# A change to a kernel

A Trainium2 kernel in Tile for eight cores. Each change is traced through the code before it is run; then its result is given, and at the end why.

## The inputs

From the reference program:

~~~python
D_MODEL = 1024
BATCH = 1
SEQ = 1024
DEPTH = 1
N_META = 16
ROPE_THETA = 500000.0
NORM_EPS = 1e-5
DA_HEADS = 8
DA_HEAD_DIM = 64
DA_V_DIM = 2 * DA_HEAD_DIM
DA_QK_WIDTH = DA_HEADS * 2 * DA_HEAD_DIM
DA_WIDTH = DA_HEADS * DA_V_DIM
DA_ROT_DIM = DA_HEAD_DIM // 4
Q_BLOCK = 128
GLA_HEADS = 4
GLA_KEY_DIM = D_MODEL // 2
GLA_VAL_DIM = D_MODEL
GLA_DK = GLA_KEY_DIM // GLA_HEADS
GLA_DV = GLA_VAL_DIM // GLA_HEADS
GLA_GATE_RANK = 16
GLA_GATE_NORMALIZER = 16.0
GLA_CHUNK = 64
IN_SPLITS = (DA_QK_WIDTH, DA_QK_WIDTH, DA_WIDTH, DA_WIDTH,
             GLA_KEY_DIM, GLA_KEY_DIM, GLA_VAL_DIM, GLA_VAL_DIM,
             GLA_GATE_RANK,
             D_MODEL, D_MODEL)
W_IN_COLS = 4 * 1024 + 512 + 512 + 1024 + 1024 + 16 + 2 * 1024
kernel_name = "hybrid_diffattn_gla_gated_block"
_drawn_inputs = setup_float32
def setup_float32(seed: int = 0) -> dict:
    key = jax.random.key(0)
    ks = jax.random.split(key, 17)
    f32 = jnp.float32
    n = lambda k, shape, s: jax.random.normal(k, shape, f32) * s
    return {
        "x": n(ks[0], (BATCH, SEQ, D_MODEL), 1.0),
        "meta_tokens": n(ks[1], (N_META, D_MODEL), 1.0),
        "norm_w": 1.0 + n(ks[2], (DEPTH, D_MODEL), 0.02),
        "w_in": n(ks[3], (DEPTH, D_MODEL, W_IN_COLS), D_MODEL ** -0.5),
        "lam_q1": n(ks[4], (DEPTH, DA_HEAD_DIM), 0.1),
        "lam_k1": n(ks[5], (DEPTH, DA_HEAD_DIM), 0.1),
        "lam_q2": n(ks[6], (DEPTH, DA_HEAD_DIM), 0.1),
        "lam_k2": n(ks[7], (DEPTH, DA_HEAD_DIM), 0.1),
        "da_subln_w": 1.0 + n(ks[8], (DEPTH, DA_V_DIM), 0.02),
        "gla_gate_w2": n(ks[9], (DEPTH, GLA_GATE_RANK, GLA_KEY_DIM), GLA_GATE_RANK ** -0.5),
        "gla_gate_b": n(ks[10], (DEPTH, GLA_KEY_DIM), 0.01),
        "gla_norm_w": 1.0 + n(ks[11], (DEPTH, GLA_DV), 0.02),
        "w_branch_a": n(ks[12], (DEPTH, DA_WIDTH, D_MODEL), DA_WIDTH ** -0.5),
        "w_branch_b": n(ks[13], (DEPTH, GLA_VAL_DIM, D_MODEL), GLA_VAL_DIM ** -0.5),
        "w_out": n(ks[14], (DEPTH, D_MODEL, D_MODEL), D_MODEL ** -0.5),
        "final_norm_w": 1.0 + n(ks[15], (D_MODEL,), 0.02),
    }
def setup_float32(seed=0):
    import zlib
    import numpy as np
    out = dict(_drawn_inputs(seed))
    spreads = {}
    factors = {'norm_w': 3.398,
     'lam_k1': 7.521,
     'lam_q2': 8.0,
     'lam_k2': 3.013,
     'da_subln_w': 34.987,
     'gla_gate_b': 27.094,
     'gla_norm_w': 28.973,
     'final_norm_w': 8.178}
    for name, (base, spread) in spreads.items():
        noise = np.random.default_rng([zlib.crc32(name.encode()), seed]).standard_normal(out[name].shape)
        drawn = base * np.exp(spread * noise) if base else spread * noise
        out[name] = __import__('jax').numpy.asarray(drawn.astype(out[name].dtype))
    for name, factor in factors.items():
        out[name] = (out[name] * factor).astype(out[name].dtype)
    return out
def setup_inputs():
    return {k: jnp.asarray(v).astype(jnp.bfloat16) for k, v in setup_float32(0).items()}
~~~

## The kernel

This version passes the check below. Parts that the changes do not touch are left out, as marked.

~~~python
import math
# ... lines 2 to 7 stand in the diff
    tile_mesh_alltoall_device,
)
AF = mybir.ActivationFunctionType
ALU = mybir.AluOpType
AX = mybir.AxisListType
F32 = mybir.dt.float32
BF16 = mybir.dt.bfloat16
GROUPS = [list(range(8))]
N_META = 16
LAM_INIT = 0.8 - 0.6 * math.exp(-0.3 * 0)
EPS = 1e-5
NEG = -1.0e30
def input_shard_spec():
    return {}
def _tables():
    i = np.arange(128)
    ident = np.eye(128)
    rot = np.zeros((128, 128))
    for base in (0, 64):
        for r in range(8):
            rot[base + 8 + r, base + r] = -1.0
            rot[base + r, base + 8 + r] = 1.0
    causal = np.where(i[None, :] <= i[:, None], 0.0, NEG)
    base16 = ((i[:, None] // 16 == i[None, :] // 16) & (i[:, None] <= i[None, :])).astype(float)
    consts = np.concatenate([ident, rot, causal, base16], axis=1)
    half = 8
# ... lines 34 to 42 left out
    trig = np.concatenate([cos, sin], axis=1)
# ... lines 44 to 50 left out
def kernel(tc, ins, outs):
    nc = tc.nc
    PE, V, S, G, SP = nc.tensor, nc.vector, nc.scalar, nc.gpsimd, nc.sync
# ... lines 54 to 61 left out
    pid = SP.partition_id()
    gh = pid // 2
    pe_pid = PE.partition_id()
    off = PE.snap((pe_pid % 2) * 512)
    from contextlib import ExitStack
    with ExitStack() as es:
        pool = es.enter_context(tc.sbuf_pool(name="sb", bufs=1))
        work = es.enter_context(tc.sbuf_pool(name="work", bufs=2))
        p_s = es.enter_context(tc.psum_pool(name="p_s", bufs=2))
        p_m = es.enter_context(tc.psum_pool(name="p_m", bufs=2))
        p_t = es.enter_context(tc.psum_pool(name="p_t", bufs=2))
        def mm_ps(shape, dtype=F32, name="mm"):
            return p_m.tile(shape, dtype, name=name, tag="mm")
        def at_ps(shape, dtype=F32, name="at"):
            return p_t.tile(shape, dtype, name=name, tag="at")
        consts = pool.tile([128, 512], BF16, name="consts")
        S.dma_start(out=consts[:], in_=c_d[:])
        ident, rot = consts[:, 0:128], consts[:, 128:256]
        causal, base16 = consts[:, 256:384], consts[:, 384:512]
        nw_b = pool.tile([128, 8], BF16, name="nw_b")
        S.dma_start(out=nw_b[:], in_=ins["norm_w"][0].rearrange("(k p) -> p k", p=128))
        xt = [pool.tile([128, 1024], BF16, name=f"xt{i}") for i in range(8)]
        for i in range(4):
            SP.dma_start(out=xt[i][:], in_=x[i * 128 : (i + 1) * 128, :])
        def load_cols(dst, col, width):
            SP.dma_start(out=dst, in_=w_in[:, bass.ds(col, width)].rearrange("(k p) c -> p k c", p=128))
        w_aq = pool.tile([128, 8, 128], BF16, name="w_aq")
        w_ak = pool.tile([128, 8, 128], BF16, name="w_ak")
        w_vz = pool.tile([128, 8, 256], BF16, name="w_vz")
        xm = pool.tile([128, 1024], BF16, name="xm")
        G.memset(xm[:], 0.0)
# ... lines 93 to 98 left out
        load_cols(w_ak[:], 1024 + pid * 128, 128)
        SP.dma_start(out=xm[112:128, :], in_=ins["meta_tokens"][:, :])
        for base in (0, 64):
            SP.dma_start(out=trig[base : base + 16, :], in_=t_d[base : base + 16, :])
        load_cols(w_aq[:], pid * 128, 128)
        for i in range(4, 8):
            SP.dma_start(out=xt[i][:], in_=x[i * 128 : (i + 1) * 128, :])
        w_lr = pool.tile([128, 8, 128], BF16, name="w_lr")
        G.memset(w_lr[:], 0.0)
        G.dma_start(out=w_lr[:, :, 0:16], in_=w_in[:, 7168:7184].rearrange("(k p) c -> p k c", p=128))
        w2b = pool.tile([128, 128], BF16, name="w2b")
        G.memset(w2b[:], 0.0)
        SP.dma_start(out=w2b[0:16, :], in_=ins["gla_gate_w2"][0][:, bass.ds(gh * 128, 128)])
        gb_b = pool.tile([128, 1], BF16, name="gb_b")
        SP.dma_start(out=gb_b[:], in_=ins["gla_gate_b"][0][bass.ds(gh * 128, 128)].unsqueeze(1))
        load_cols(w_vz[:, :, 0:128], 2048 + pid * 128, 128)
        load_cols(w_vz[:, :, 128:256], 3072 + pid * 128, 128)
        metamask = pool.tile([128, 1], F32, name="metamask")
        G.dma_start(out=metamask[:], in_=mm_d[:])
        lamv = pool.tile([128, 4, 64], BF16, name="lamv")
        for n, nm in enumerate(("lam_q1", "lam_q2", "lam_k1", "lam_k2")):
            G.dma_start(out=lamv[:, n, :], in_=ins[nm][0].partition_broadcast(128))
        sw_b = pool.tile([128, 3], BF16, name="sw_b")
        G.dma_start(out=sw_b[:, 0:1], in_=ins["da_subln_w"][0].unsqueeze(1))
        G.dma_start(out=sw_b[:, 1:3], in_=ins["gla_norm_w"][0].rearrange("(k p) -> p k", p=128))
# ... lines 124 to 131 left out
        SP.dma_start(out=sel[:], in_=sel_d[bass.ds(pid, 1)].rearrange("o p c -> (o p) c"))
        xo = pool.tile([128, 1024], BF16, name="xo")
        for i in range(8):
            SP.dma_start(out=xo[i * 16 : (i + 1) * 16, :], in_=x[bass.ds(pid * 16 + i * 128, 16), :])
        w_a = pool.tile([128, 8, 1024], BF16, name="w_a")
        w_b = pool.tile([128, 8, 1024], BF16, name="w_b")
        w_gt = pool.tile([128, 8, 256], BF16, name="w_gt")
        load_cols(w_gt[:, :, 0:128], 7184 + pid * 128, 128)
        load_cols(w_gt[:, :, 128:256], 8208 + pid * 128, 128)
        SP.dma_start(out=w_b[:], in_=ins["w_branch_b"][0].rearrange("(k p) c -> p k c", p=128))
        SP.dma_start(out=w_a[:], in_=ins["w_branch_a"][0].rearrange("(k p) c -> p k c", p=128))
        w_o = pool.tile([128, 8, 1024], BF16, name="w_o")
        SP.dma_start(out=w_o[:], in_=ins["w_out"][0].rearrange("(k p) c -> p k c", p=128))
        fw = pool.tile([128, 1024], BF16, name="fw")
        SP.dma_start(out=fw[:], in_=ins["final_norm_w"][:].partition_broadcast(128))
        S.preload_act_table_set("natural_log_exp_and_others")
        nhalf = pool.tile([128, 8], F32, name="nhalf")
        G.memset(nhalf[:], -0.5)
# ... lines 150 to 152 left out
        V.tensor_copy(identf[:], ident)
        wps = p_s.tile([128, 1024], F32, name="s_ps", tag="s_ps")
        for _ in range(10):
            PE.matmul(wps[:, 0:512], lhsT=warm[:, 0:128], rhs=warm[:], start=True, stop=True)
        def rsqrt_mean(ss, inv_n, name):
            a = work.tile([128, 1], F32, name="rs_a", bufs=4)
            r = work.tile([128, 1], F32, name="rs_r", bufs=4)
            G.tensor_scalar(out=a[:], in0=ss, scalar1=inv_n, scalar2=EPS, op0=ALU.mult, op1=ALU.add)
            G.tensor_tensor(r[:], a[:], nhalf[:, 0:1], ALU.pow)
            return r
        uT = pool.tile([128, 8, 1040], BF16, name="uT")
        ssx = pool.tile([128, 9], F32, name="ssx")
        rst = pool.tile([128, 9], F32, name="rst")
        Rb = pool.tile([128, 1040], F32, name="Rb")
        def sumsq(src, dst, on_act):
            if on_act:
                junk = work.tile([128, 1024], BF16, name="junk", bufs=1)
                S.activation(out=junk[:], in_=src, func=AF.Square, accum_out=dst)
            else:
                junk2 = work.tile([128, 1024], BF16, name="junk2", bufs=1)
                V.scalar_tensor_tensor(out=junk2[:], in0=src, scalar=1.0, in1=src, op0=ALU.mult, op1=ALU.mult, accum_out=dst)
        def row_scale(c0, c1):
            a = work.tile([128, 4], F32, name="rsx_a")
            G.tensor_scalar(out=a[:, 0 : c1 - c0], in0=ssx[:, c0:c1], scalar1=1.0 / 1024, scalar2=EPS, op0=ALU.mult, op1=ALU.add)
            G.tensor_tensor(rst[:, c0:c1], a[:, 0 : c1 - c0], nhalf[:, 0 : c1 - c0], ALU.pow)
            rp = mm_ps([128, 512])
            for c in range(c0, c1):
                PE.transpose(rp[:, (c - c0) * 128 : (c - c0 + 1) * 128], rst[:, c : c + 1].to_broadcast([128, 128]), identf[:])
            if c0 < 8:
                S.copy(out=Rb[:, c0 * 128 : c1 * 128], in_=rp[:])
            else:
                S.copy(out=Rb[:, 1024:1040], in_=rp[:, 112:128])
        flip = [0]
        def evac_scale(dst, src, scale):
            flip[0] ^= 1
            if flip[0]:
                V.tensor_scalar(out=dst, in0=src, scalar1=scale, scalar2=None, op0=ALU.mult)
            else:
                S.activation(out=dst, in_=src, func=AF.Copy, scale=scale)
        def evac_copy(dst, src):
            flip[0] ^= 1
            if flip[0]:
                V.tensor_copy(dst, src)
            else:
                S.copy(out=dst, in_=src)
        def make_uT(hf):
            for k in range(8):
                if k % 4 == 0:
                    ps4 = p_s.tile([128, 4, 512], BF16, name="uT_ps", tag="s_ps")
                for i in range(4):
                    PE.transpose(ps4[:, k % 4, i * 128 : (i + 1) * 128], xt[4 * hf + i][:, k * 128 : (k + 1) * 128], ident)
                evac_scale(uT[:, k, hf * 512 : (hf + 1) * 512], ps4[:, k % 4, :], nw[:, k : k + 1])
# ... lines 205 to 208 left out
        kT = pool.tile([128, 1040], BF16, name="kT")
        qz = [pool.tile([128, 1024], BF16, name=f"qz{m}") for m in range(2)]
        G.memset(qz[0][:], 0.0)
        G.memset(qz[1][:], 0.0)
        def proj_rope(w, c0, n, scale, is_q):
            ps = mm_ps([128, 512])
            for k in range(8):
                PE.matmul(ps[:, 0:n], lhsT=w[:, k, :], rhs=uT[:, k, c0 : c0 + n], start=(k == 0), stop=(k == 7))
            raw = work.tile([128, 512], BF16, name="raw")
            V.scalar_tensor_tensor(out=raw[:, 0:n], in0=ps[:, 0:n], scalar=scale, in1=Rb[:, c0 : c0 + n], op0=ALU.mult, op1=ALU.mult)
            ps2 = mm_ps([128, 512])
            PE.matmul(ps2[:, 0:n], lhsT=rot, rhs=raw[:, 0:n], start=True, stop=True)
            a = work.tile([128, 512], BF16, name="rope_a")
            G.tensor_tensor(a[:, 0:n], raw[:, 0:n], cos[:, c0 : c0 + n], ALU.mult)
            b = work.tile([128, 512], BF16, name="rope_b")
            V.tensor_tensor(b[:, 0:n], ps2[:, 0:n], sin[:, c0 : c0 + n], ALU.mult)
            if is_q:
                for m in range(2):
                    r = slice(64 * m, 64 * m + 64)
                    V.tensor_tensor(qz[m][r, c0 : c0 + n], a[r, 0:n], b[r, 0:n], ALU.add)
            else:
                V.tensor_tensor(kT[:, c0 : c0 + n], a[:, 0:n], b[:, 0:n], ALU.add)
        make_uT(0)
        ps = mm_ps([128, 8, 128], BF16)
        for k in range(8):
            PE.transpose(ps[:, k, :], xm[:, k * 128 : (k + 1) * 128], ident)
        V.tensor_tensor(uT[:, :, 1024:1040], ps[:, :, 112:128], nw[:].unsqueeze(2).to_broadcast([128, 8, 16]), ALU.mult)
# ... lines 236 to 259 stand in the diff
        V.tensor_copy(Rg[:, 0:16], Rb[:, 1024:1040])
        V.tensor_copy(Rg[:, 16:528], Rb[:, bass.ds(voff, 512)])
        rg = pool.tile([128, 4], F32, name="rg")
        V.tensor_copy(rg[:], rst[:, bass.ds(vcol, 4)])
        rgh = pool.tile([128, 4], F32, name="rgh")
        V.tensor_scalar(out=rgh[:], in0=rg[:], scalar1=0.5, scalar2=None, op0=ALU.mult)
        lrT = pool.tile([128, 528], BF16, name="lrT")
        ps = p_s.tile([128, 1024], F32, name="s_ps", tag="s_ps")
        for k in range(8):
            PE.matmul(ps[:, 496:512], lhsT=w_lr[:, k, :], rhs=uT[:, k, 1024:1040], start=(k == 0), stop=(k == 7))
        for k in range(8):
            PE.matmul(ps[:, 512:1024], lhsT=w_lr[:, k, :], rhs=uT[:, k, bass.ds(off, 512)], start=(k == 0), stop=(k == 7))
        V.tensor_tensor(lrT[:], ps[:, 496:1024], Rg[:], ALU.mult)
# ... lines 273 to 278 stand in the diff
        ln_inst = S.activation(out=t_abs[:], in_=t_abs[:], func=AF.Ln, bias=1.0)
        lg = pool.tile([128, 528], F32, name="lg")
        V.tensor_scalar(out=lg[:], in0=gk_ps[:, 496:1024], scalar1=gb[:], scalar2=0.0, op0=ALU.add, op1=ALU.min)
        G.tensor_tensor(lg[:], lg[:], t_abs[:], ALU.subtract)
        ones = pool.tile([128, 528], BF16, name="ones")
# ... lines 284 to 312 stand in the diff
        zg = pool.tile([128, 4, 256], BF16, name="zg")
        ps = p_s.tile([128, 1024], F32, name="s_ps", tag="s_ps")
        for k in range(8):
            PE.matmul(ps[:, 496:512], lhsT=w_gk[:, k, :], rhs=uT[:, k, 1024:1040], start=(k == 0), stop=(k == 7))
        for k in range(8):
            PE.matmul(ps[:, 512:1024], lhsT=w_gk[:, k, :], rhs=uT[:, k, bass.ds(off, 512)], start=(k == 0), stop=(k == 7))
        V.tensor_tensor(gk[:], ps[:, 496:1024], Rg[:], ALU.mult)
        for n in range(5):
            ps = mm_ps([128, 512])
            for k in range(8):
                lhsT = uT[:, k, 912:1040] if n == 0 else uT[:, k, bass.ds(off + 128 * (n - 1), 128)]
                PE.matmul(ps[:, 0:256], lhsT=lhsT, rhs=w_g[:, k, 0:256], start=(k == 0), stop=(k == 7))
            evac_scale(vg[:, n, :], ps[:, 0:256], rmeta[:] if n == 0 else rg[:, n - 1 : n])
        ps = mm_ps([128, 512])
        for k in range(8):
            PE.matmul(ps[:], lhsT=w_gq[:, k, :], rhs=uT[:, k, bass.ds(off, 512)], start=(k == 0), stop=(k == 7))
        V.scalar_tensor_tensor(out=gq[:], in0=ps[:], scalar=128.0 ** -0.5, in1=Rg[:, 16:528], op0=ALU.mult, op1=ALU.mult)
        bm = bc[:, 0:16]
        br = bc[:, 16:528].rearrange("p (n t) -> p n t", t=128)
        bprev = bc[:, 15:527].rearrange("p (n t) -> p n t", t=128)[:, :, 0:1]
        blast = br[:, :, 127:128]
        gq3 = gq[:].rearrange("p (n t) -> p n t", t=128)
        gk3 = gk[:, 16:528].rearrange("p (n t) -> p n t", t=128)
        dif = pool.tile([128, 4, 128], F32, name="dif", tag="xt0")
        G.tensor_tensor(dif[:], br, bprev.to_broadcast([128, 4, 128]), ALU.subtract)
        eq = pool.tile([128, 4, 128], BF16, name="eq", tag="lg")
        S.activation(out=eq[:], in_=dif[:], func=AF.Exp, scale=1.0 / 16)
# ... lines 340 to 342 left out
        G.tensor_tensor(dif2[:], blast.to_broadcast([128, 4, 128]), br, ALU.subtract)
        ek = pool.tile([128, 4, 128], BF16, name="ek", tag="t_abs")
        S.activation(out=ek[:], in_=dif2[:], func=AF.Exp, scale=1.0 / 16)
        Ks = pool.tile([128, 5, 128], BF16, name="Ks")
        G.memset(Ks[:, 4, :], 0.0)
        V.tensor_tensor(Ks[:, 0:4, :], ek[:], gk3, ALU.mult)
        difm = pool.tile([128, 16], F32, name="difm")
        G.tensor_tensor(difm[:], bc[:, 15:16].to_broadcast([128, 16]), bm, ALU.subtract)
        ekm = pool.tile([128, 16], BF16, name="ekm")
        S.activation(out=ekm[:], in_=difm[:], func=AF.Exp, scale=1.0 / 16)
# ... lines 353 to 355 left out
        G.tensor_tensor(dd[:].unsqueeze(2), blast, bprev, ALU.subtract)
        S.activation(out=dcy[:], in_=dd[:], func=AF.Exp, scale=1.0 / 16)
        dst = pool.tile([128, 5], F32, name="dst")
        ds_ = pool.tile([128, 5], F32, name="ds_")
        G.tensor_tensor(ds_[:, 0:4].unsqueeze(2), bprev, bc[:, 15:16].unsqueeze(1).to_broadcast([128, 4, 1]), ALU.subtract)
        G.tensor_tensor(ds_[:, 4:5], bc[:, 527:528], bc[:, 15:16], ALU.subtract)
        S.activation(out=dst[:], in_=ds_[:], func=AF.Exp, scale=1.0 / 16)
        ps = mm_ps([128, 5, 128], BF16)
        for n in range(5):
            PE.transpose(ps[:, n, :], Ks[:, n, :], ident)
        K2 = pool.tile([128, 5, 128], BF16, name="K2")
        evac_copy(K2[:], ps[:])
        Sm = pool.tile([128, 256], F32, name="Sm")
        ps = mm_ps([128, 256])
        PE.matmul(ps[:], lhsT=K2[:, 4, :], rhs=vg[:, 0, :], start=True, stop=True)
        V.tensor_copy(Sm[:], ps[:])
        Sl = [None]
        for n in range(4):
            ps = mm_ps([128, 256])
            PE.matmul(ps[:], lhsT=K2[:, n, :], rhs=vg[:, n + 1, :], start=True, stop=True)
            sn = pool.tile([128, 256], F32, name=f"Sl{n + 1}")
            if n == 0:
                V.tensor_copy(sn[:], ps[:])
            else:
                V.scalar_tensor_tensor(out=sn[:], in0=Sl[n][:], scalar=dcy[:, n : n + 1], in1=ps[:], op0=ALU.mult, op1=ALU.add)
            Sl.append(sn)
        sfin = pool.tile([128, 256], BF16, name="sfin")
# ... lines 383 to 457 stand in the diff
        G.tensor_tensor(d16[:], b16, b16[:, :, 7:8].to_broadcast([128, 32, 16]), ALU.subtract)
        V.tensor_scalar(out=d16[:], in0=d16[:], scalar1=640.0, scalar2=-640.0, op0=ALU.min, op1=ALU.max)
        X0 = pool.tile([128, 512], BF16, name="X0", tag="ones")
        X1 = pool.tile([128, 512], BF16, name="X1", tag="lrT")
        d16f = d16[:].rearrange("p m t -> p (m t)")
        S.activation(out=X0[:], in_=d16f, func=AF.Exp, scale=1.0 / 16)
        S.activation(out=X1[:], in_=d16f, func=AF.Exp, scale=-1.0 / 16)
        V.tensor_tensor(X0[:], X0[:], gq[:], ALU.mult)
        V.tensor_tensor(X1[:], X1[:], gk[:, 16:528], ALU.mult)
        ps = mm_ps([128, 4, 128])
        for n in range(4):
            c = slice(n * 128, (n + 1) * 128)
            PE.matmul(ps[:, n, :], lhsT=X1[:, c], rhs=X0[:, c], start=True, stop=True)
        V.tensor_tensor(A[:], ps[:], base16.unsqueeze(1).to_broadcast([128, 4, 128]), ALU.mult)
        for h in (16, 32, 64):
            nb = 512 // (2 * h)
            bh = bc[:, 16:528].rearrange("p (m t) -> p m t", t=2 * h)
            ref = bh[:, :, h - 1 : h].to_broadcast([128, nb, h])
            dh = pool.tile([128, nb, 2 * h], F32, name=f"dh{h}", tag={16: "xt3", 32: "xt4", 64: "xt5"}[h])
            G.tensor_tensor(dh[:, :, 0:h], ref, bh[:, :, 0:h], ALU.subtract)
            G.tensor_tensor(dh[:, :, h:], bh[:, :, h:], ref, ALU.subtract)
            Xh = pool.tile([128, nb, 2 * h], BF16, name=f"Xh{h}")
            S.activation(out=Xh[:], in_=dh[:], func=AF.Exp, scale=1.0 / 16)
            gqh = gq[:].rearrange("p (m t) -> p m t", t=2 * h)
            gkh = gk[:, 16:528].rearrange("p (m t) -> p m t", t=2 * h)
            V.tensor_tensor(Xh[:, :, 0:h], Xh[:, :, 0:h], gkh[:, :, 0:h], ALU.mult)
            V.tensor_tensor(Xh[:, :, h:], Xh[:, :, h:], gqh[:, :, h:], ALU.mult)
            ps = mm_ps([128, 4, 64])
            per = nb // 4
            for n in range(4):
                blk = Xh[:, n * per : (n + 1) * per, :]
                PE.matmul(ps[:, n, :], lhsT=blk.rearrange("p m t -> p (m t)"), rhs=blk[:, :, h:], start=True, stop=True)
# ... lines 490 to 495 stand in the diff
                PE.matmul(ps[:, 0:256], lhsT=uT[:, k, bass.ds(off + 128 * n, 128)], rhs=w_g[:, k, 256:512], start=(k == 0), stop=(k == 7))
# ... lines 497 to 503 stand in the diff
            for hf in range(2):
                ps = mm_ps([128, 512], name="gate_ps")
                for k in range(8):
                    PE.matmul(ps[:], lhsT=w_gt[:, k, g * 128 : (g + 1) * 128], rhs=uT[:, k, hf * 512 : (hf + 1) * 512], start=(k == 0), stop=(k == 7))
                gs = work.tile([128, 512], F32, name="gs", tag="junk2", bufs=1)
                V.tensor_tensor(gs[:], ps[:], Rb[:, hf * 512 : (hf + 1) * 512], ALU.mult)
                tanh_insts.append(S.activation(
                    out=gtS[:, :, g, 4 * hf : 4 * hf + 4, :].rearrange("p r i j -> p i r j"),
                    in_=gs[:].rearrange("p (i r j) -> p i r j", i=4, r=8), func=AF.Tanh, scale=0.5))
        v_pid = V.partition_id()
        S0 = pool.tile([128, 256], F32, name="S0")
        V.tensor_scalar(out=S0[:], in0=srcv[:, bass.ds((v_pid // 2) * 2, 1), :].squeeze(1), scalar1=sel[:, 1:2], scalar2=None, op0=ALU.mult)
        V.scalar_tensor_tensor(out=S0[:], in0=Sm[:], scalar=sel[:, 0:1], in1=S0[:], op0=ALU.mult, op1=ALU.add)
        Sn = pool.tile([128, 4, 256], BF16, name="Sn", tag="w_ak")
        V.tensor_copy(Sn[:, 0, :], S0[:])
        for n in range(1, 4):
            V.scalar_tensor_tensor(out=Sn[:, n, :], in0=S0[:], scalar=dst[:, n : n + 1], in1=Sl[n][:], op0=ALU.mult, op1=ALU.add)
        og_ps = p_s.tile([128, 4, 256], F32, name="og_ps", tag="s_ps")
        ssg = pool.tile([128, 4], F32, name="ssg")
        rga = pool.tile([128, 4], F32, name="rga")
        for n in range(4):
            PE.matmul(og_ps[:, n, :], lhsT=A[:, n, :], rhs=vg[:, n + 1, :], start=True, stop=False)
            PE.matmul(og_ps[:, n, :], lhsT=Qs[:, n, :], rhs=Sn[:, n, :], start=False, stop=True)
            jk = work.tile([128, 256], BF16, name="jkg")
            S.activation(out=jk[:], in_=og_ps[:, n, :], func=AF.Square, accum_out=ssg[:, n : n + 1])
        G.tensor_scalar(out=rga[:], in0=ssg[:], scalar1=1.0 / 256, scalar2=EPS, op0=ALU.mult, op1=ALU.add)
        G.tensor_tensor(rga[:], rga[:], nhalf[:, 0:4], ALU.pow)
        G.tensor_tensor(rga[:], rga[:], rg[:], ALU.mult)
        oT = mm_ps([128, 2, 4, 128], BF16, name="ogT")
        for n in range(4):
            og = work.tile([128, 256], BF16, name="ogg")
            V.scalar_tensor_tensor(out=og[:], in0=og_ps[:, n, :], scalar=rga[:, n : n + 1], in1=zg[:, n, :], op0=ALU.mult, op1=ALU.mult)
            for vh in range(2):
                PE.transpose(oT[:, vh, n, :], og[:, vh * 128 : (vh + 1) * 128], ident)
        for vh in range(2):
# ... lines 539 to 548 stand in the diff
        obRv = sBR[:, :, 0:128].rearrange("p (h s) (v t) -> p h v s t", s=2, v=2)
        def branch(wt, rhs, gate, mdst, g2):
            ps = mm_ps([128, 4, 128], name="y_ps")
            for c in range(4):
                cb = g2 * 4 + c
# ... lines 554 to 566 stand in the diff
        h2 = pool.tile([128, 1024], F32, name="h2", tag="trig")
        sq = pool.tile([128, 2], F32, name="sq")
        for c in range(2):
            cs = slice(c * 512, (c + 1) * 512)
            ps = mm_ps([128, 512])
            for k in range(8):
                PE.matmul(ps[:], lhsT=mT[:, k, :], rhs=w_o[:, k, cs], start=(k == 0), stop=(k == 7))
            V.scalar_tensor_tensor(out=h2[:, cs], in0=ps[:], scalar=0.5, in1=xo[:, cs], op0=ALU.mult, op1=ALU.add)
            jk = work.tile([128, 512], BF16, name="jkf", tag="junk", bufs=1)
            S.activation(out=jk[:], in_=h2[:, cs], func=AF.Square, accum_out=sq[:, c : c + 1])
        sst = pool.tile([128, 1], F32, name="sst")
        G.tensor_tensor(sst[:], sq[:, 0:1], sq[:, 1:2], ALU.add)
# ... lines 579 to 589 stand in the diff
            tc.add_manual_dep(
                ti.ins, ln_inst.ins.name,
                mybir.DependencyInfo(mybir.DependencyClass.NoSync, mybir.DependencyReason.DATA),
                reason="one table switch",
            )
~~~

## The check

Each version is built for the chip and then run in the instruction-level simulator with its race detector on. The run must end, and the outputs must be finite and agree with the reference within bounds. A version can fail by a data race, a semaphore race, a deadlock, NaN or inf, wrong values, a read of memory that it has not written, or a refusal by the build. The simulator fills memory that was never written with NaN and refuses most reads of bytes that still belong to an earlier tile. Tile gives a tile its slot at its first write; tiles of one tag take their slots in the order in which the code first writes them, while other ready work may be reordered; a deadlock over slots is found when the kernel is built.

## Change 1, to the kernel above

~~~diff
--- before.py
+++ after.py
@@ -2,6 +2,7 @@
 import ml_dtypes
 import numpy as np
 import concourse.bass as bass
+from concourse.replica_groups import get_cc_xor_peer_info
 from concourse import mybir
 from concourse.kernels.custom_comms.mesh import (
     tile_mesh_allgather_device,
@@ -236,24 +237,11 @@
         sumsq(xm[:], ssx[:, 8:9], True)
         row_scale(8, 9)
         proj_rope(w_ak, 0, 512, 1.0, False)
+        proj_rope(w_ak, 1024, 16, 1.0, False)
         proj_rope(w_aq, 0, 512, 0.125, True)
         make_uT(1)
         rmeta = pool.tile([128, 1], F32, name="rmeta")
         G.tensor_tensor(rmeta[:], rst[:, 8:9], metamask[:], ALU.mult)
-        gb = pool.tile([128, 1], F32, name="gb")
-        V.tensor_copy(gb[:], gb_b[:])
-        sw = pool.tile([128, 3], F32, name="sw")
-        V.tensor_scalar(out=sw[:, 0:1], in0=sw_b[:, 0:1], scalar1=0.5 * (1.0 - LAM_INIT), scalar2=None, op0=ALU.mult)
-        V.tensor_scalar(out=sw[:, 1:3], in0=sw_b[:, 1:3], scalar1=0.5, scalar2=None, op0=ALU.mult)
-        lp = pool.tile([128, 2, 64], F32, name="lp")
-        V.tensor_tensor(lp[:], lamv[:, 0:2, :], lamv[:, 2:4, :], ALU.mult)
-        ls = pool.tile([128, 2], F32, name="ls")
-        V.reduce_sum(out=ls[:], in_=lp[:], axis=AX.X)
-        le = pool.tile([128, 2], F32, name="le")
-        S.activation(out=le[:], in_=ls[:], func=AF.Exp)
-        neglam = pool.tile([128, 1], F32, name="neglam")
-        V.tensor_tensor(neglam[:], le[:, 1:2], le[:, 0:1], ALU.subtract)
-        V.tensor_scalar(out=neglam[:], in0=neglam[:], scalar1=-LAM_INIT, scalar2=None, op0=ALU.add)
         voff = V.snap((V.partition_id() % 2) * 512)
         vcol = V.snap((V.partition_id() % 2) * 4)
         Rg = pool.tile([128, 528], F32, name="Rg")
@@ -273,6 +261,8 @@
         gk_ps = p_s.tile([128, 1024], F32, name="s_ps", tag="s_ps")
         PE.matmul(gk_ps[:, 496:512], lhsT=w2b[:], rhs=lrT[:, 0:16], start=True, stop=True)
         PE.matmul(gk_ps[:, 512:1024], lhsT=w2b[:], rhs=lrT[:, 16:528], start=True, stop=True)
+        gb = pool.tile([128, 1], F32, name="gb")
+        V.tensor_copy(gb[:], gb_b[:])
         t_abs = pool.tile([128, 528], F32, name="t_abs")
         S.activation(out=t_abs[:], in_=gk_ps[:, 496:1024], func=AF.Abs, bias=gb[:])
         S.activation(out=t_abs[:], in_=t_abs[:], func=AF.Exp, scale=-1.0)
@@ -284,29 +274,111 @@
         G.memset(ones[:], 1.0)
         bc = pool.tile([128, 528], F32, name="bc")
         V.tensor_tensor_scan(out=bc[:], data0=ones[:], data1=lg[:], initial=0.0, op0=ALU.mult, op1=ALU.add)
-        proj_rope(w_ak, 512, 512, 1.0, False)
-        proj_rope(w_aq, 512, 512, 0.125, True)
-        proj_rope(w_ak, 1024, 16, 1.0, False)
         va = pool.tile([128, 9, 128], BF16, name="va")
         zs = pool.tile([128, 8, 128], BF16, name="zs")
         tanh_insts = []
         rsth = pool.tile([128, 8], F32, name="rsth")
         V.tensor_scalar(out=rsth[:], in0=rst[:, 0:8], scalar1=0.5, scalar2=None, op0=ALU.mult)
         def values(i):
-            ps = mm_ps([128, 512])
-            if i == 8:
-                for k in range(8):
-                    PE.matmul(ps[:, 0:128], lhsT=uT[:, k, 912:1040], rhs=w_vz[:, k, 0:128], start=(k == 0), stop=(k == 7))
-                V.tensor_scalar(out=va[:, 8, :], in0=ps[:, 0:128], scalar1=rmeta[:], scalar2=None, op0=ALU.mult)
-                return
+            ps = mm_ps([128, 512], name="v_ps")
+            c = 912 if i == 8 else i * 128
             for k in range(8):
-                PE.matmul(ps[:, 0:256], lhsT=uT[:, k, i * 128 : (i + 1) * 128], rhs=w_vz[:, k, :], start=(k == 0), stop=(k == 7))
-            S.activation(out=va[:, i, :], in_=ps[:, 0:128], func=AF.Copy, scale=rst[:, i : i + 1])
+                PE.matmul(ps[:, 0:128], lhsT=uT[:, k, c : c + 128], rhs=w_vz[:, k, 0:128], start=(k == 0), stop=(k == 7))
+            S.activation(out=va[:, i, :], in_=ps[:, 0:128], func=AF.Copy, scale=rmeta[:] if i == 8 else rst[:, i : i + 1])
+        def zgate(i):
+            ps = mm_ps([128, 512], name="z_ps")
+            for k in range(8):
+                PE.matmul(ps[:, 0:128], lhsT=uT[:, k, i * 128 : (i + 1) * 128], rhs=w_vz[:, k, 128:256], start=(k == 0), stop=(k == 7))
             th = work.tile([128, 128], BF16, name="th")
-            tanh_insts.append(S.activation(out=th[:], in_=ps[:, 128:256], func=AF.Tanh, scale=rsth[:, i : i + 1]))
-            V.scalar_tensor_tensor(out=zs[:, i, :], in0=th[:], scalar=1.0, in1=ps[:, 128:256], op0=ALU.add, op1=ALU.mult)
-        for i in (8, 0, 1, 2, 3, 4, 5, 6, 7):
+            tanh_insts.append(S.activation(out=th[:], in_=ps[:, 0:128], func=AF.Tanh, scale=rsth[:, i : i + 1]))
+            V.scalar_tensor_tensor(out=zs[:, i, :], in0=th[:], scalar=1.0, in1=ps[:, 0:128], op0=ALU.add, op1=ALU.mult)
+        oaS = pool.tile([128, 8, 8, 16], BF16, name="oaS")
+        o_sb = pool.tile([128, 8, 128], F32, name="o_sb", tag="w_vz")
+        ssa = pool.tile([128, 8], F32, name="ssa")
+        def attend(i):
+            nr = 128 * (i + 1)
+            E, l = [], work.tile([128, 2], F32, name="l", bufs=3)
+            for m in range(2):
+                q = qz[m][:, i * 128 : (i + 1) * 128]
+                s_ps = p_s.tile([128, 1024], F32, name="s_ps", tag="s_ps")
+                over = i == 7
+                n = nr if over else nr + 16
+                for c0 in range(0, n, 512):
+                    c1 = min(c0 + 512, n)
+                    r1 = min(c1, nr)
+                    if r1 > c0:
+                        PE.matmul(s_ps[:, c0:r1], lhsT=q, rhs=kT[:, c0:r1], start=True, stop=False, skip_group_check=True)
+                    if c1 > nr:
+                        PE.matmul(s_ps[:, nr:c1], lhsT=q, rhs=kT[:, 1024:1040], start=(r1 <= c0), stop=True, skip_group_check=True)
+                PE.matmul(s_ps[:, nr - 128 : nr], lhsT=ident, rhs=causal, start=False, stop=True, skip_group_check=True)
+                nm = work.tile([128, 1], F32, name="nm", bufs=4)
+                V.tensor_reduce(out=nm[:], in_=s_ps[:, 0:n], axis=AX.X, op=ALU.max, negate=True)
+                e = work.tile([128, 1040], BF16, name=f"E{m}")
+                if over:
+                    m_ps = at_ps([128, 512], name="m_ps")
+                    PE.matmul(m_ps[:, 0:16], lhsT=q, rhs=kT[:, 1024:1040], start=True, stop=True)
+                    nm2 = work.tile([128, 1], F32, name="nm2")
+                    V.tensor_reduce(out=nm2[:], in_=m_ps[:, 0:16], axis=AX.X, op=ALU.max, negate=True)
+                    V.tensor_tensor(nm[:], nm[:], nm2[:], ALU.min)
+                    l2 = work.tile([128, 1], F32, name="l2")
+                    S.activation(out=e[:, nr : nr + 16], in_=m_ps[:, 0:16], func=AF.Exp, bias=nm[:], accum_out=l2[:])
+                S.activation(out=e[:, 0:n], in_=s_ps[:, 0:n], func=AF.Exp, bias=nm[:], accum_out=l[:, m : m + 1])
+                if over:
+                    V.tensor_tensor(l[:, m : m + 1], l[:, m : m + 1], l2[:], ALU.add)
+                E.append(e)
+            rl = work.tile([128, 2], F32, name="rl", bufs=3)
+            V.reciprocal(rl[:], l[:])
+            D = work.tile([128, 2, 128], BF16, name="D")
+            V.tensor_scalar(out=D[:, 0, :], in0=ident, scalar1=rl[:, 0:1], scalar2=None, op0=ALU.mult)
+            V.tensor_scalar(out=D[:, 1, :], in0=ident, scalar1=rl[:, 1:2], scalar2=neglam[:], op0=ALU.mult, op1=ALU.mult)
+            blocks = [(j * 128, j) for j in range(i + 1)] + [(nr - 112, 8)]
+            PT = work.tile([128, 9, 128], BF16, name="PT")
+            for b0 in range(0, len(blocks), 4):
+                grp = blocks[b0 : b0 + 4]
+                pt_ps = at_ps([128, 4, 128], name="pt")
+                for g, (col, _) in enumerate(grp):
+                    PE.matmul(pt_ps[:, g, :], lhsT=E[0][:, col : col + 128], rhs=D[:, 0, :], start=True, stop=False)
+                    PE.matmul(pt_ps[:, g, :], lhsT=E[1][:, col : col + 128], rhs=D[:, 1, :], start=False, stop=True)
+                evac_copy(PT[:, b0 : b0 + len(grp), :], pt_ps[:, 0 : len(grp), :])
+            o_ps = at_ps([128, 512], name="o_ps")
+            for b, (_, vb) in enumerate(blocks):
+                PE.matmul(o_ps[:, 0:128], lhsT=PT[:, b, :], rhs=va[:, vb, :], start=(b == 0), stop=(b == len(blocks) - 1))
+            V.tensor_copy(o_sb[:, i, :], o_ps[:, 0:128])
+            jk = work.tile([128, 128], BF16, name="jk")
+            S.activation(out=jk[:], in_=o_ps[:, 0:128], func=AF.Square, accum_out=ssa[:, i : i + 1])
+        def attend_norm(i0, i1):
+            n = i1 - i0
+            a = work.tile([128, 4], F32, name="an_a")
+            r = work.tile([128, 4], F32, name="an_r")
+            G.tensor_scalar(out=a[:, 0:n], in0=ssa[:, i0:i1], scalar1=1.0 / 128, scalar2=EPS, op0=ALU.mult, op1=ALU.add)
+            G.tensor_tensor(a[:, 0:n], a[:, 0:n], nhalf[:, 0:n], ALU.pow)
+            G.tensor_tensor(r[:, 0:n], a[:, 0:n], rst[:, i0:i1], ALU.mult)
+            oT = mm_ps([128, 4, 128], BF16, name="oT")
+            for i in range(i0, i1):
+                og = work.tile([128, 128], BF16, name="og")
+                V.scalar_tensor_tensor(out=og[:], in0=o_sb[:, i, :], scalar=r[:, i - i0 : i - i0 + 1], in1=zs[:, i, :], op0=ALU.mult, op1=ALU.mult)
+                PE.transpose(oT[:, i - i0, :], og[:], ident)
+            evac_scale(oaS[:, :, i0:i1, :], oT[:, 0:n, :].rearrange("p i (r j) -> p r i j", r=8), sw[:, 0:1])
+        sw = pool.tile([128, 3], F32, name="sw")
+        V.tensor_scalar(out=sw[:, 0:1], in0=sw_b[:, 0:1], scalar1=0.5 * (1.0 - LAM_INIT), scalar2=None, op0=ALU.mult)
+        V.tensor_scalar(out=sw[:, 1:3], in0=sw_b[:, 1:3], scalar1=0.5, scalar2=None, op0=ALU.mult)
+        lp = pool.tile([128, 2, 64], F32, name="lp")
+        V.tensor_tensor(lp[:], lamv[:, 0:2, :], lamv[:, 2:4, :], ALU.mult)
+        ls = pool.tile([128, 2], F32, name="ls")
+        V.reduce_sum(out=ls[:], in_=lp[:], axis=AX.X)
+        le = pool.tile([128, 2], F32, name="le")
+        S.activation(out=le[:], in_=ls[:], func=AF.Exp)
+        neglam = pool.tile([128, 1], F32, name="neglam")
+        V.tensor_tensor(neglam[:], le[:, 1:2], le[:, 0:1], ALU.subtract)
+        V.tensor_scalar(out=neglam[:], in0=neglam[:], scalar1=-LAM_INIT, scalar2=None, op0=ALU.add)
+        for i in (8, 0, 1, 2, 3):
             values(i)
+        attend(3)
+        proj_rope(w_ak, 512, 512, 1.0, False)
+        proj_rope(w_aq, 512, 512, 0.125, True)
+        for i in (4, 5, 6, 7):
+            values(i)
+        attend(7)
         gq = pool.tile([128, 512], BF16, name="gq")
         gk = pool.tile([128, 528], BF16, name="gk")
         vg = pool.tile([128, 5, 256], BF16, name="vg")
@@ -383,75 +455,8 @@
         V.scalar_tensor_tensor(out=sfin[:], in0=Sm[:], scalar=dst[:, 4:5], in1=Sl[4][:], op0=ALU.mult, op1=ALU.add)
         srcv = pool.tile([128, 8, 256], BF16, name="srcv")
         tile_mesh_allgather_device(tc, srcv[:], sfin[:], "R p f -> S p R f", replica_groups=GROUPS)
-        oaS = pool.tile([128, 8, 8, 16], BF16, name="oaS")
-        o_sb = pool.tile([128, 8, 128], F32, name="o_sb", tag="w_vz")
-        ssa = pool.tile([128, 8], F32, name="ssa")
-        def attend(i):
-            nr = 128 * (i + 1)
-            E, l = [], work.tile([128, 2], F32, name="l", bufs=3)
-            for m in range(2):
-                q = qz[m][:, i * 128 : (i + 1) * 128]
-                s_ps = p_s.tile([128, 1024], F32, name="s_ps", tag="s_ps")
-                over = i == 7
-                n = nr if over else nr + 16
-                for c0 in range(0, n, 512):
-                    c1 = min(c0 + 512, n)
-                    r1 = min(c1, nr)
-                    if r1 > c0:
-                        PE.matmul(s_ps[:, c0:r1], lhsT=q, rhs=kT[:, c0:r1], start=True, stop=False, skip_group_check=True)
-                    if c1 > nr:
-                        PE.matmul(s_ps[:, nr:c1], lhsT=q, rhs=kT[:, 1024:1040], start=(r1 <= c0), stop=True, skip_group_check=True)
-                PE.matmul(s_ps[:, nr - 128 : nr], lhsT=ident, rhs=causal, start=False, stop=True, skip_group_check=True)
-                nm = work.tile([128, 1], F32, name="nm", bufs=4)
-                V.tensor_reduce(out=nm[:], in_=s_ps[:, 0:n], axis=AX.X, op=ALU.max, negate=True)
-                e = work.tile([128, 1040], BF16, name=f"E{m}")
-                if over:
-                    m_ps = at_ps([128, 512], name="m_ps")
-                    PE.matmul(m_ps[:, 0:16], lhsT=q, rhs=kT[:, 1024:1040], start=True, stop=True)
-                    nm2 = work.tile([128, 1], F32, name="nm2")
-                    V.tensor_reduce(out=nm2[:], in_=m_ps[:, 0:16], axis=AX.X, op=ALU.max, negate=True)
-                    V.tensor_tensor(nm[:], nm[:], nm2[:], ALU.min)
-                    l2 = work.tile([128, 1], F32, name="l2")
-                    S.activation(out=e[:, nr : nr + 16], in_=m_ps[:, 0:16], func=AF.Exp, bias=nm[:], accum_out=l2[:])
-                S.activation(out=e[:, 0:n], in_=s_ps[:, 0:n], func=AF.Exp, bias=nm[:], accum_out=l[:, m : m + 1])
-                if over:
-                    V.tensor_tensor(l[:, m : m + 1], l[:, m : m + 1], l2[:], ALU.add)
-                E.append(e)
-            rl = work.tile([128, 2], F32, name="rl", bufs=3)
-            V.reciprocal(rl[:], l[:])
-            D = work.tile([128, 2, 128], BF16, name="D")
-            V.tensor_scalar(out=D[:, 0, :], in0=ident, scalar1=rl[:, 0:1], scalar2=None, op0=ALU.mult)
-            V.tensor_scalar(out=D[:, 1, :], in0=ident, scalar1=rl[:, 1:2], scalar2=neglam[:], op0=ALU.mult, op1=ALU.mult)
-            blocks = [(j * 128, j) for j in range(i + 1)] + [(nr - 112, 8)]
-            PT = work.tile([128, 9, 128], BF16, name="PT")
-            for b0 in range(0, len(blocks), 4):
-                grp = blocks[b0 : b0 + 4]
-                pt_ps = at_ps([128, 4, 128], name="pt")
-                for g, (col, _) in enumerate(grp):
-                    PE.matmul(pt_ps[:, g, :], lhsT=E[0][:, col : col + 128], rhs=D[:, 0, :], start=True, stop=False)
-                    PE.matmul(pt_ps[:, g, :], lhsT=E[1][:, col : col + 128], rhs=D[:, 1, :], start=False, stop=True)
-                evac_copy(PT[:, b0 : b0 + len(grp), :], pt_ps[:, 0 : len(grp), :])
-            o_ps = at_ps([128, 512], name="o_ps")
-            for b, (_, vb) in enumerate(blocks):
-                PE.matmul(o_ps[:, 0:128], lhsT=PT[:, b, :], rhs=va[:, vb, :], start=(b == 0), stop=(b == len(blocks) - 1))
-            V.tensor_copy(o_sb[:, i, :], o_ps[:, 0:128])
-            jk = work.tile([128, 128], BF16, name="jk")
-            S.activation(out=jk[:], in_=o_ps[:, 0:128], func=AF.Square, accum_out=ssa[:, i : i + 1])
-        def attend_norm(i0, i1):
-            n = i1 - i0
-            a = work.tile([128, 4], F32, name="an_a")
-            r = work.tile([128, 4], F32, name="an_r")
-            G.tensor_scalar(out=a[:, 0:n], in0=ssa[:, i0:i1], scalar1=1.0 / 128, scalar2=EPS, op0=ALU.mult, op1=ALU.add)
-            G.tensor_tensor(a[:, 0:n], a[:, 0:n], nhalf[:, 0:n], ALU.pow)
-            G.tensor_tensor(r[:, 0:n], a[:, 0:n], rst[:, i0:i1], ALU.mult)
-            oT = mm_ps([128, 4, 128], BF16, name="oT")
-            for i in range(i0, i1):
-                og = work.tile([128, 128], BF16, name="og")
-                V.scalar_tensor_tensor(out=og[:], in0=o_sb[:, i, :], scalar=r[:, i - i0 : i - i0 + 1], in1=zs[:, i, :], op0=ALU.mult, op1=ALU.mult)
-                PE.transpose(oT[:, i - i0, :], og[:], ident)
-            evac_scale(oaS[:, :, i0:i1, :], oT[:, 0:n, :].rearrange("p i (r j) -> p r i j", r=8), sw[:, 0:1])
-        attend(7)
         attend(6)
+        attend(5)
         A = pool.tile([128, 4, 128], BF16, name="A")
         b16 = bc[:, 16:528].rearrange("p (m t) -> p m t", t=16)
         d16 = pool.tile([128, 32, 16], F32, name="d16", tag="xt2")
@@ -490,6 +495,10 @@
             for m in range(per):
                 r = slice(2 * h * m, 2 * h * m + h)
                 evac_copy(A[r, :, 2 * h * m + h : 2 * h * (m + 1)], ps[r, :, h * m : h * (m + 1)])
+        for i in range(8):
+            zgate(i)
+        attend(4)
+        attend_norm(4, 8)
         for n in range(4):
             ps = mm_ps([128, 512])
             for k in range(8):
@@ -497,7 +506,6 @@
             th = work.tile([128, 256], BF16, name="thg")
             tanh_insts.append(S.activation(out=th[:], in_=ps[:, 0:256], func=AF.Tanh, scale=rgh[:, n : n + 1]))
             V.scalar_tensor_tensor(out=zg[:, n, :], in0=th[:], scalar=1.0, in1=ps[:, 0:256], op0=ALU.add, op1=ALU.mult)
-        attend(5)
         sB = pool.tile([128, 8, 3 * 128], BF16, name="sB")
         gtS = sB[:, :, 128:384].rearrange("p r (g i j) -> p r g i j", g=2, i=8)
         for g in range(2):
@@ -539,10 +547,11 @@
             evac_scale(sB[:, :, vh * 64 : vh * 64 + 64].rearrange("p r (n j) -> p r n j", n=4), oT[:, vh, :, :].rearrange("p n (r j) -> p r n j", r=8), sw[:, 1 + vh : 2 + vh])
         sBR = pool.tile([128, 8, 384], BF16, name="sBR", tag="w_g")
         tile_mesh_alltoall_device(tc, sBR[:], sB[:], replica_groups=GROUPS)
-        attend(4)
-        attend_norm(4, 8)
-        attend(3)
         attend(2)
+        attend(1)
+        attend(0)
+        fin = pool.tile([128, 7, 1024], BF16, name="fin", tag="uT")
+        SP.dma_start(out=fin[:], in_=x[0:896, :].rearrange("(r p) d -> p r d", p=128))
         mT = pool.tile([128, 8, 128], BF16, name="mT", tag="w_aq")
         m_a = pool.tile([128, 8, 128], BF16, name="m_a", tag="xt6")
         m_b = pool.tile([128, 8, 128], BF16, name="m_b", tag="xt7")
@@ -554,13 +563,11 @@
                 for k in range(8):
                     PE.matmul(ps[:, c, :], lhsT=wt[:, k, cb * 128 : (cb + 1) * 128], rhs=rhs(k), start=(k == 0), stop=(k == 7))
             V.scalar_tensor_tensor(out=mdst[:, g2 * 4 : g2 * 4 + 4, :], in0=sBR[:, g2 * 4 : g2 * 4 + 4, gate], scalar=1.0, in1=ps[:], op0=ALU.add, op1=ALU.mult)
-        for g2 in range(2):
-            branch(w_b, lambda k: obRv[:, k // 2, k % 2, :, :], slice(256, 384), m_b, g2)
-        attend(1)
-        attend(0)
         attend_norm(0, 4)
         oaR = pool.tile([128, 8, 128], BF16, name="oaR", tag="xt1")
         tile_mesh_alltoall_device(tc, oaR[:], oaS[:].rearrange("p r i j -> p r (i j)"), replica_groups=GROUPS)
+        for g2 in range(2):
+            branch(w_b, lambda k: obRv[:, k // 2, k % 2, :, :], slice(256, 384), m_b, g2)
         for g2 in range(2):
             branch(w_a, lambda k: oaR[:, k, :], slice(128, 256), m_a, g2)
             V.tensor_tensor(mT[:, g2 * 4 : g2 * 4 + 4, :], m_a[:, g2 * 4 : g2 * 4 + 4, :], m_b[:, g2 * 4 : g2 * 4 + 4, :], ALU.add)
@@ -579,11 +586,29 @@
         r = rsqrt_mean(sst[:], 1.0 / 1024, "r")
         res = pool.tile([128, 1024], BF16, name="res", tag="xm")
         V.scalar_tensor_tensor(out=res[:], in0=h2[:], scalar=r[:], in1=fw[:], op0=ALU.mult, op1=ALU.mult)
-        fin = pool.tile([128, 8, 1024], BF16, name="fin", tag="uT")
-        tile_mesh_allgather_device(tc, fin[:], res[:], "R p f -> S p R f", replica_groups=GROUPS)
+        outv = out.rearrange("(i r j) d -> i r j d", i=8, r=8)
         for i in range(8):
-            SP.dma_start(
-                out=out[i * 128 : (i + 1) * 128, :].rearrange("(r j) d -> j r d", r=8),
+            (SP if i % 2 else S).dma_start(out=outv[i, 0], in_=res[i * 16 : (i + 1) * 16, :])
+        with tc.collective(replica_groups=GROUPS, shared_outs=[fin[:]], sems=1) as cc:
+            (recv,) = cc.sems
+            for arm in tc.SwitchCoreId([mybir.EngineType.Pool], n=128):
+                me = arm.logical % 8
+                chip = arm.logical - me
+                if me == 0:
+                    cc.wait_entry_barrier(synchronizes=[fin[:]])
+                    total = 0
+                    for r in range(1, 8):
+                        total += get_cc_xor_peer_info(chip + r, r, node_id_4=arm.node_id_4).peer_dma_mask.bit_count()
+                    cc.wait_inc(recv, total, acquire=[fin[:]])
+                else:
+                    peer = get_cc_xor_peer_info(arm.logical, me, node_id_4=arm.node_id_4)
+                    cc.remote_dma(
+                        fin[:, me - 1, :], res[:], remote_sem=recv,
+                        pid=peer.peer_pid, routing_id=peer.peer_routing_id, dma_engine_mask=peer.peer_dma_mask,
+                    )
+        for i in range(8):
+            (SP if i % 2 else S).dma_start(
+                out=outv[i, 1:8].rearrange("r j d -> j r d"),
                 in_=fin[i * 16 : (i + 1) * 16, :, :],
             )
         for ti in tanh_insts:
~~~

### Trace

1. The diff, hunk by hunk.
 - The import adds `get_cc_xor_peer_info`.
 - `proj_rope(w_ak, 1024, 16, ...)` moves ahead of `make_uT(1)`. It writes `kT[:, 1024:1040]` through tag "mm".
 - `gb` moves to just before `t_abs`. `sw`, `lp`, `ls`, `le` and `neglam` move to just before the first `attend`.
 - `values` splits into `values` (`w_vz[:, :, 0:128]`) and `zgate` (`w_vz[:, :, 128:256]`).
 - The attend order becomes 3, 7, 6, 5, 4, 2, 1, 0. The definition of `o_sb` (tag "w_vz") moves earlier.
 - `zgate(0..7)`, `attend(4)` and `attend_norm(4, 8)` now follow the A blocks.
 - `fin` becomes `[128, 7, 1024]` in tag "uT", filled from `x`. Branch b moves after the second all-to-all.
 - The final all-gather becomes a gather into core 0 with semaphore `recv`. The output DMAs are split over SP and ACT.

2. Moved small tiles. `gb` is written before the Abs that takes `bias=gb[:]` and before `lg`. `neglam` and `sw` are written before `attend(3)` and `attend_norm` read them. These close.

3. The meta keys. The moved `proj_rope` reads `uT[:, k, 1024:1040]`, written by the `V.tensor_tensor` over `ps[:, :, 112:128]`. It also reads `Rb[:, 1024:1040]`, written by `row_scale(8, 9)`. Both precede it, so this closes.

4. `attend(3)`: nr = 512 and n = 528. For c0 = 0, columns 0:512 come from `kT[:, 0:512]`, written by the first key projection. For c0 = 512, r1 = 512 is not above c0, so only the meta matmul runs, into 512:528 with start=True in the second bank. The causal matmul adds to 384:512 with start=False. The blocks are 0..3 plus (400, 8). `va[:, 8, :]` is zero on its first 112 rows through `rmeta`, and `values` has run for 8, 0, 1, 2, 3. `qz` columns 384:512 exist. This closes.

5. `attend(7)` needs keys up to 1024 and `va` 4..7; both are written just before it. `attend(2)`: n = 400 in one bank. The meta part has start=False after a start=True in that bank. By the Trainium skill's PSUM page, the start clears the bits of the whole bank, so the meta columns are overwritten with the product. This closes.

6. `values` for i = 8 reads uT 912:1040, complete after `make_uT(1)`. `zgate` uses `rsth` from `rst[:, 0:8]`. Its PSUM tile has 512 floats, one bank. `attend_norm(4, 8)` and `attend_norm(0, 4)` read `zs` after all eight zgates. This closes.

7. Does `o_sb` in the slot of `w_vz` deadlock? The pool has bufs=1. The first `o_sb` write is `V.tensor_copy(o_sb[:, 3, :], ...)`, while `zgate(7)` still has to read `w_vz`. That copy must therefore wait for every zgate.
 - Tag "at" has two slots. `o_ps` of attend(3) keeps one. The two `m_ps`, three `pt` and `o_ps` of attend(7) pass through the other in turn, and the last keeps it. The `pt` of attend(6) then stops.
 - The E and D tiles of attend(3) and (7) are free by then, so attend(6) and (5) fill both slots of E0, E1 and D. Their `s_ps` tiles are released by the exps.
 - The w_gk product, also in tag "s_ps", lies between attend(7) and (6) and needs only attend(7)'s exps.
 - zgate needs "mm" slots, `w_vz`, `rsth` and "th". The "mm" tiles before it (projections, values, GLA, A) contain nothing from an attend, and attends use only p_s and p_t.
 So zgate can run as other ready work, free `w_vz` and release the copies. On the printed lines there is no cycle, only lost overlap.

8. Space and shapes of `fin`. It takes 7 × 1024 × 2 = 14336 bytes, against 8 × 1040 × 2 = 16640 for `uT`. The last `uT` readers, the gate products, precede its fill in the code. The fill `x[0:896, :]` is `[128, 7, 1024]` and fits.

9. Output indexing. Core r holds rows i * 128 + r * 16 + j at partition i * 16 + j. `outv[i, 0]` takes core 0's own `res`; `outv[i, 1:8]` takes `fin`, whose slot me - 1 holds core me. The shapes are `[16, 7, 1024]` on both sides. On core 0 the values match the reference. On the other cores `out` holds their own block and rows of `x`. Whether their copies are compared is not shown.

10. The `recv` count. Core 0 sums the mask popcounts for r = 1..7 with `get_cc_xor_peer_info(chip + r, r, ...)`. Sender me uses the same function with `arm.logical` = chip + me and xor me, so each mask is counted once. `cc.wait_inc(recv, total, acquire=[fin[:]])` can be satisfied and orders core 0's later reads of `fin`.

11. What orders a sender's write with core 0's own use of those bytes? Core 0 writes `fin` with `SP.dma_start(out=fin[:], in_=x[0:896, :]...)`, after its `uT` readers finish. Senders write `fin[:, me - 1, :]` on core 0 by `cc.remote_dma`. The only entry wait printed is `cc.wait_entry_barrier(synchronizes=[fin[:]])`, in the arm `if me == 0`. The else arm goes straight from `peer = ...` to `cc.remote_dma(...)`.

12. Could the second all-to-all supply that order? A sender's `res` depends on `oaR`, so on core 0 having sent `oaS`. `oaS` depends on the attends, `zs` and `sw`, not on `fin`. The fill is on the SP queue, written earlier in the code, but no line ties its completion to that send. The DMA page of the Trainium skill says that the completion semaphore is the order available between DMAs, so an earlier issue proves nothing. The first all-to-all depends on the gate products that read `uT`, which covers the old readers, but not the fill.

13. Core 0's barrier wait does hold core 0's Pool. It cannot hold a sender that does not wait, and a receiver has no remote write of its own to guard. Whether `cc.remote_dma` waits for the peer by itself is not printed. On the printed lines, the fill and the seven incoming writes touch the same SBUF bytes with no order.

14. Weighing. The attention reorder, the shared `w_vz` slot and the index arithmetic close. The open place is the gather: core 0's fill of `fin` against the remote writes, with the printed entry wait only on the receiving arm. The detector needs no unlucky timing to report an unordered pair. Less likely are wrong values, if every core's output is compared, and a pass, if the remote write carries its own entry wait. The forecast is a data race on `fin`.

Verdict before the run: it fails with a data race (chance of passing: 42 in 100).

### Result

The version passed the check.

## Why change 1 passed

A near version read memory that it had not written, or went out of bounds:

~~~text
concourse.bass_interp.WorkerFailure: Worker process crashed during simulation: 1 (exit code 1), 2 (exit code 1), 3 (exit code 1), 4 (exit code 1), 5 (exit code 1), 6 (exit code 1), 7 (exit code 1), 8 (exit code 1)
Worker 1 raised RuntimeError: Attempt to read data for sbuf tensor kT_219 (id: 45) accessed memory that's uninitialized
(The other workers' errors are in this exception's `raised`, and on stderr.)
~~~

From that version to this one:

~~~diff
--- before.py
+++ after.py
@@ -238,4 +238,5 @@
         row_scale(8, 9)
         proj_rope(w_ak, 0, 512, 1.0, False)
+        proj_rope(w_ak, 1024, 16, 1.0, False)
         proj_rope(w_aq, 0, 512, 0.125, True)
         make_uT(1)
@@ -376,5 +377,4 @@
         proj_rope(w_ak, 512, 512, 1.0, False)
         proj_rope(w_aq, 512, 512, 0.125, True)
-        proj_rope(w_ak, 1024, 16, 1.0, False)
         for i in (4, 5, 6, 7):
             values(i)
~~~

The place that could most easily have broken is the early `attend(3)`. It computes n = nr + 16 = 528 and runs `PE.matmul(s_ps[:, nr:c1], lhsT=q, rhs=kT[:, 1024:1040], ...)`, so the 16 meta keys must already be in `kT`. The only writer of those columns is `proj_rope(w_ak, 1024, 16, 1.0, False)`, through `V.tensor_tensor(kT[:, c0 : c0 + n], ...)`. The change puts that call beside the first key projection, ahead of `attend(3)`; its own inputs, `uT[:, :, 1024:1040]` and `Rb[:, 1024:1040]`, are written before it.

In the near version the call stood after `attend(3)`, with the second key projection. Tile takes a read's dependency from the writes already traced, so the later write could not feed the earlier read. The message names `kT_219` as uninitialized, which fits: `attend(3)`'s other keys, `kT[:, 0:512]`, were written. The exact instruction is not named, but the two versions differ only in the place of this call, and the meta matmul of `attend(3)` is the only read of `kT` that stands ahead of its write. The rule, that a matmul's operand needs an earlier write in the code, is shown by the code and the message.

The `fin` gather also passed. That the collective orders core 0's fill against the senders' writes is likely, through `shared_outs=[fin[:]]`; its mechanism is not printed.

On a chip. No chip run of this version is shown, and a pass in the simulator leaves that open.

The trace in hindsight. Steps 13 and 14 went wrong. Step 11 quoted `cc.wait_entry_barrier(synchronizes=[fin[:]])` as it stands, and step 12 rightly found no order for the fill in the all-to-alls. Step 13 then took the barrier's place in the `me == 0` arm to mean that senders go unheld. It noted that the peer wait of `cc.remote_dma` is not printed, yet concluded "with no order". The printed lines point the other way: core 0 is the only receiver, and `fin` is named in `shared_outs`. That was evidence for a handshake, though not proof.

Step 13's "does hold core 0's Pool" was also unproved. Step 10 spoke of `cc.wait_inc` correctly: it holds no engine itself, and core 0's later reads and writes of `fin` wait for the count.

Steps 3 and 4 did reach the deciding place. Step 3 closed the early meta projection, and step 4 used its columns, though it never said what would happen if that call stayed with the second key projection.

To carry over. When an attention block is moved ahead of other projections, list every column range of the key tile that it reads, the extra meta columns included, and find the call that writes each one earlier in the code.
